# A change to a kernel

A Trainium2 kernel in Tile. Each change is traced through the code before it is run; then its result is given, and at the end why.

## The inputs

From the reference program:

~~~python
D_MODEL = 1024
BATCH = 1
SEQ = 256
DEPTH = 1
CHUNK = 64
N_META = 16
D_MIX = D_MODEL
ATT_W = D_MIX // 2
ATT_HEADS = 4
HEAD_DIM = ATT_W // (2 * ATT_HEADS)
ATT_Q = ATT_HEADS * 2 * HEAD_DIM
ATT_V = ATT_HEADS * 2 * HEAD_DIM
SSM_W = D_MIX - ATT_W
SSM_CG = 16
SSM_G = SSM_W // SSM_CG
SSM_N = 64
IN_COLS = 2 * ATT_Q + ATT_V + SSM_W
N_BUCKETS = 32
MAX_DISTANCE = 128
Q_BLOCK = 128
N_EXPERTS = 32
TOP_K = 4
D_FF = D_MODEL
SWIGLU_LIMIT = 7.0
SWIGLU_ALPHA = 1.702
MOE_BLOCK = 256
LN_EPS = 1e-5
NEG_INF = -1e30
DEEPNORM_ALPHA = (2.0 * DEPTH) ** 0.25
DEEPNORM_BETA = (8.0 * DEPTH) ** -0.25
kernel_name = "hymba_diffattn_s5_moe_deepnorm"
~~~

The reference program's inputs, by name, type and shape:

~~~text
x: float32 [1, 256, 1024]
meta_tokens: float32 [16, 1024]
ln_in_g: float32 [1024]
ln_in_b: float32 [1024]
rel_bias: float32 [32, 4]
w_in: float32 [1, 1024, 2048]
lambda_q1: float32 [1, 64]
lambda_k1: float32 [1, 64]
lambda_q2: float32 [1, 64]
lambda_k2: float32 [1, 64]
subln_g: float32 [1, 128]
a_re: float32 [1, 32, 64]
a_im: float32 [1, 32, 64]
log_step: float32 [1, 32]
b_re: float32 [1, 32, 64, 16]
b_im: float32 [1, 32, 64, 16]
c_re: float32 [1, 32, 16, 64]
c_im: float32 [1, 32, 16, 64]
d_skip: float32 [1, 512]
w_glu: float32 [1, 512, 512]
b_glu: float32 [1, 512]
w_out: float32 [1, 1024, 1024]
ln1_g: float32 [1, 1024]
ln1_b: float32 [1, 1024]
w_router: float32 [1, 1024, 32]
b_router: float32 [1, 32]
w_gate: float32 [1, 32, 1024, 1024]
b_gate: float32 [1, 32, 1024]
w_up: float32 [1, 32, 1024, 1024]
b_up: float32 [1, 32, 1024]
w_down: float32 [1, 32, 1024, 1024]
b_down: float32 [1, 32, 1024]
ln2_g: float32 [1, 1024]
ln2_b: float32 [1, 1024]
~~~

## The kernel

This version passes the check below. Parts that the changes do not touch are left out, as marked.

~~~python
import math
from contextlib import ExitStack
import numpy as np
import concourse.bass as bass
import concourse.tile as tile
from concourse import mybir
from concourse.bass import ds
from concourse._compat import with_exitstack
F32 = mybir.dt.float32
BF = mybir.dt.bfloat16
FR = mybir.dt.float32r
I32 = mybir.dt.int32
AF = mybir.ActivationFunctionType
OP = mybir.AluOpType
AX = mybir.AxisListType
PSUM = bass.MemoryType.PSUM
DRAM = bass.MemoryType.DRAM
D = 1024
NT = 256
NM = 16
NP = NT + NM
NE = 32
ALPHA = 2.0 ** 0.25
EPS = 1e-5
NB = 399
GROUPS = [[("f0", 64), ("f1", 64)], [(6, 64), (28, 32), (27, 32)], [(1, 128)], [(7, 64), (26, 32), (25, 32)],
          [(2, 128)], [(8, 64), (24, 32), (23, 32)], [(0, 128)], [(0, 64), (22, 32), (21, 32)],
          [(9, 64), (20, 32), (19, 32)], [(3, 128)], [(12, 64), (13, 64)], [(4, 128)], [(14, 64), (15, 64)],
          [(5, 128)], [(10, 64), (18, 32), (17, 32)], [(11, 64), (16, 32), (29, 32)]]
ORDER, CAPS, UNITS = [], [], []
for _g, _us in enumerate(GROUPS):
    _o = 0
    for _r, _m in _us:
        if _r not in ORDER:
            ORDER.append(_r)
            CAPS.append(0)
        _t = ORDER.index(_r)
        UNITS.append((_t, _g, _o, CAPS[_t], _m))
        CAPS[_t] += _m
        _o += _m
NG = len(GROUPS)
LOOP_AT = 28
MAGIC = 12582912.0
_SIN = [-1.0 / 6, 1.0 / 120, -1.0 / 5040, 1.0 / 362880, -1.0 / 39916800, 1.0 / 6227020800]
_COS = [-1.0 / 2, 1.0 / 24, -1.0 / 720, 1.0 / 40320, -1.0 / 3628800, 1.0 / 479001600, -1.0 / 87178291200]
_EXP = [1.0, 1.0 / 2, 1.0 / 6, 1.0 / 24, 1.0 / 120, 1.0 / 720, 1.0 / 5040]
PI1, PI2, PI3 = 3.140625, 253.0 / 2 ** 18, 170.0 / 2 ** 26
PI4 = math.pi - PI1 - PI2 - PI3
LAM_INIT = 0.8 - 0.6 * math.exp(-0.3 * 0)
LN2H, LN2L = 0.693359375, -2.12194440054690583e-4
def pap(ap, off, dims):
    return bass.AP(tensor=ap.tensor, offset=ap.offset + off, ap=[list(d) for d in dims])
@with_exitstack
def hybrid_layer(ctx, tc, I, out):
    nc = tc.nc
    V, S, G, T, SP = nc.vector, nc.scalar, nc.gpsimd, nc.tensor, nc.sync
    ctx.enter_context(tc.manual_schedule())
    per = ctx.enter_context(tc.tile_pool(name="per", bufs=1))
    low = ctx.enter_context(tc.tile_pool(name="low", bufs=1, reuse_waits="tile"))
    dram = ctx.enter_context(tc.tile_pool(name="scr", bufs=1, space=DRAM))
    psp = ctx.enter_context(tc.tile_pool(name="ps", bufs=1, space=PSUM))
    PS = psp.tile([128, 8, 512], F32, name="PS")
    bank = [0]
    def nb(n=1):
        b = bank[0]
        if b + n > 8:
            b = 0
        bank[0] = (b + n) % 8
        return b
    def slot(i, shape, name, dt=F32):
        return per.tile(shape, dt, name=name, tag=f"slot{i}")
    HALVED = (0, 2, 5, 8)
    def parts4(i, name, dt=F32):
        if i in HALVED:
            t_ = [slot(f"{i}{c}", [128, 2, D], name, dt) for c in "ab"]
            return [t_[k // 2][:, k % 2] for k in range(4)]
        t_ = slot(i, [128, 4, D], name, dt)
        return [t_[:, k] for k in range(4)]
    def lw(shape, name, dt=F32, tag=None, bufs=None):
        return low.tile(shape, dt, name=name, tag=tag or name, bufs=bufs)
    mid = ExitStack()
    mpool = mid.enter_context(tc.tile_pool(name="mid", bufs=1, side="right", reuse_waits="tile"))
    def mt(shape, name, dt=F32, tag=None):
        return mpool.tile(shape, dt, name=name, tag=tag or name)
    pre = ExitStack()
    pool = pre.enter_context(tc.tile_pool(name="pre", bufs=1, reuse_waits="tile"))
    def pt(shape, name, dt=F32, tag=None, bufs=None):
        return pool.tile(shape, dt, name=name, tag=tag or name, bufs=bufs)
    early = ExitStack()
    epool = early.enter_context(tc.tile_pool(name="early", bufs=1, reuse_waits="tile"))
    def et(shape, name, dt=F32):
        return epool.tile(shape, dt, name=name, tag=name)
    hr = per.tile([128, 2, D], F32, name="hr", tag="hr")
    xs5 = [slot(f"5{c}", [128, 2048], "xs5") for c in "ab"]
    xm = xs5[1][:16, 1024:2048]
    VR = pt([48, 128], "VR")
    VP = et([48, 128], "VP")
    ls = et([48, 2], "ls")
    lam4 = et([128, 4, 64], "lam4")
    def load(dst, name, off, dims):
        return SP.dma_start(dst, pap(I[name], off, dims))
    WIN = {}
    def load_win(name, s, c0, parts):
        n = 8 // parts
        if s in HALVED:
            ts = [slot(f"{s}{c}", [128, 4, 512], "w_" + name) for c in "ab"]
            WIN[name] = [t_[:, k] for t_ in ts for k in range(4)]
        else:
            t_ = slot(s, [128, 8, 512], "w_" + name)
            WIN[name] = [t_[:, k] for k in range(8)]
            ts = [t_[:, j * n:(j + 1) * n] for j in range(parts)]
        for j in range(parts):
            load(ts[j], "w_in", c0 + j * n * 128 * 2048,
                 [[2048, 128], [128 * 2048, n], [1, 512]])
    load(xm, "meta_tokens", 0, [[D, 16], [1, D]])
    load(hr[:, 0, :], "x", 0, [[D, 128], [1, D]])
    load(hr[:, 1, :], "x", 128 * D, [[D, 128], [1, D]])
    load(VR[0:8], "ln_in_g", 0, [[128, 8], [1, 128]])
    load(VR[8:16], "ln_in_b", 0, [[128, 8], [1, 128]])
    load(VP[0:16], "a_re", 0, [[128, 16], [1, 128]])
    load(VP[16:32], "a_im", 0, [[128, 16], [1, 128]])
    load(ls[32:48], "log_step", 0, [[2, 16], [1, 2]])
    for j, n in enumerate(("lambda_q1", "lambda_q2", "lambda_k1", "lambda_k2")):
        load(lam4[:, j, :], n, 0, [[0, 128], [1, 64]])
    load_win("u", 0, 1536, 2)
    eb = slot(6, [128, 4096], "eb")
    bt = eb[:, 3264:3776].rearrange("p (r a c) -> p r a c", r=2, a=16)
    for j, n in enumerate(("b_re", "b_im")):
        load(bt[:, j], n, 0, [[16, 128], [2048, 16], [1, 16]])
    load_win("q", 1, 0, 1)
    ct = et([128, 2, 4, 2, 64], "ct")
    for j, n in enumerate(("c_re", "c_im")):
        for d in range(2):
            load(ct[:, j, :, d], n, 0, [[64, 128], [8192, 4], [1, 64]])
    load(VR[16:20], "b_glu", 0, [[128, 4], [1, 128]])
    load(VR[20:21], "subln_g", 0, [[128, 1], [1, 128]])
    load(VR[21:25], "d_skip", 0, [[128, 4], [1, 128]])
    load(VR[25:33], "ln1_g", 0, [[128, 8], [1, 128]])
    load(VR[33:41], "ln1_b", 0, [[128, 8], [1, 128]])
    rb = et([32, 4], "rb")
    load(rb, "rel_bias", 0, [[4, 32], [1, 4]])
    s8a, s8b = slot("8a", [128, 2048], "s8a"), slot("8b", [128, 2048], "s8b")
    oh = s8b[:32, 1600:1600 + NB]
    load(oh, "bucket_onehot", 0, [[NB, 32], [1, NB]])
    load_win("k", 2, 512, 2)
    load_win("v", 3, 1024, 1)
    idi = et([128, 128], "idi", I32)
    G.iota(idi, pattern=[[1, 128]], base=0, channel_multiplier=-1)
    ident = per.tile([128, 128], F32, name="ident")
    V.tensor_scalar(ident, idi, 0.0, None, op0=OP.is_equal)
    mhalf = per.tile([128, 8], F32, name="mhalf")
    G.memset(mhalf, -0.5)
    AB = slot(4, [128, 2, 16, 4, 2, 16], "AB")
    B0, C0 = (s8a[:, j:j + 1024].rearrange("p (r a g c) -> p r a g c", r=2, a=16, g=2) for j in (0, 1024))
    p1, p2 = (s8b[:, j:j + 544].rearrange("p (r c) -> p r c", r=2) for j in (512, 1056))
    for t_ in (AB, B0, C0):
        x_ = t_.rearrange("p r a t g c -> p (r a t) g c") if t_ is AB else t_.rearrange("p r a g c -> p (r a) g c")
        G.memset(x_[0:64, :, 1], 0.0)
        G.memset(x_[64:128, :, 0], 0.0)
    def rstd_of(dst, var, bias, scale=1.0):
        V.tensor_scalar(dst, var, scale, bias, op0=OP.mult, op1=OP.add)
        G.tensor_tensor(dst, dst, mhalf[:dst.shape[0], :dst.shape[1]], op=OP.pow)
    st = et([128, 3, 2, 6], "st")
    mv = et([128, 3, 2], "mv")
    rs, ng = et([128, 3, 1], "rs"), et([128, 3, 1], "ng")
    rows = [(hr[:, 0, :], 128, 16), (hr[:, 1, :], 128, 144), (xm, 16, 0)]
    def norm_stats(j):
        src, n, _ = rows[j]
        for c in range(2):
            V.bn_stats(st[:n, j, c, :], src[:, c * 512:(c + 1) * 512])
        V.bn_aggr(mv[:n, j], st[:n, j])
        rstd_of(rs[:n, j], mv[:n, j, 1:2], EPS)
    def norm_act(j):
        src, n, _ = rows[j]
        V.scalar_tensor_tensor(ng[:n, j], mv[:n, j, 0:1], -1.0, rs[:n, j], op0=OP.mult, op1=OP.mult)
        S.activation(src, src, AF.Identity, bias=ng[:n, j], scale=rs[:n, j])
    def norm_rows(j):
        src, n, _ = rows[j]
        V.tensor_scalar(src, src, mv[:n, j, 0:1], rs[:n, j], op0=OP.subtract, op1=OP.mult)
    VC = per.tile([128, 96], F32, name="VC")
    hT = mt([128, 8, NP], "hT", tag="hTcat")
    A_RE, A_IM, LS = VC[:, 32:48], VC[:, 48:64], VC[:, 64:80]
    BGLU, DSK = VC[:, 16:20], VC[:, 21:25]
    norm_stats(2)
    norm_stats(0)
    norm_act(2)
    V.tensor_copy(VP[32:48].rearrange("p (a b) -> p a b", a=2), ls[32:48, :, None].to_broadcast([16, 2, 64]))
    norm_act(0)
    norm_stats(1)
    hb = [nb() for _ in range(8)]
    pb = hb[7]
    T.transpose(PS[:, pb, 280:296], VR[0:16], ident[:16, :16])
    def turn(j):
        src, n, o = rows[j]
        for db in range(8):
            T.transpose(PS[:, hb[db], o:o + n], src[:, db * 128:(db + 1) * 128], ident[:n, :n])
    V.tensor_copy(VC[:, 0:16], PS[:, pb, 280:296])
    turn(2)
    T.transpose(PS[:, pb, 304:352], VP, ident[:48, :48])
    turn(0)
    norm_rows(1)
    lt = et([128, 2, 64], "lt")
    V.tensor_tensor(lt, lam4[:, 0:2], lam4[:, 2:4], op=OP.mult)
    V.tensor_reduce(VC[:, 80:82], lt, axis=AX.X, op=OP.add)
    V.tensor_copy(VC[:, 32:80], PS[:, pb, 304:352])
    turn(1)
    def exp_poly(dst, xs, w, nm):
        xc, k, r, p = (et([128, w], f"{nm}{j}") for j in range(4))
        ki = et([128, w], nm + "i", I32)
        V.tensor_scalar(xc, xs, -87.0, 88.0, op0=OP.max, op1=OP.min)
        V.tensor_scalar(k, xc, 1.0 / math.log(2.0), MAGIC, op0=OP.mult, op1=OP.add)
        V.tensor_scalar(k, k, -MAGIC, None, op0=OP.add)
        V.scalar_tensor_tensor(r, k, -LN2H, xc, op0=OP.mult, op1=OP.add)
        V.scalar_tensor_tensor(r, k, -LN2L, r, op0=OP.mult, op1=OP.add)
        V.tensor_scalar(p, r, _EXP[6], None, op0=OP.mult)
        for c in _EXP[5::-1]:
            V.scalar_tensor_tensor(p, p, c, r, op0=OP.add, op1=OP.mult)
        V.tensor_scalar(ki, k, 127.0, 8388608.0, op0=OP.add, op1=OP.mult)
        V.scalar_tensor_tensor(dst, p, 1.0, ki.bitcast(F32), op0=OP.add, op1=OP.mult)
    def cmul(eng, dr, di, ar_, ai_, br_, bi_, u, v):
        eng.tensor_tensor(u, ar_, br_, op=OP.mult)
        eng.tensor_tensor(v, ai_, bi_, op=OP.mult)
        eng.tensor_tensor(dr, u, v, op=OP.subtract)
        eng.tensor_tensor(u, ar_, bi_, op=OP.mult)
        eng.tensor_tensor(v, ai_, br_, op=OP.mult)
        eng.tensor_tensor(di, u, v, op=OP.add)
    for db in range(8):
        if db % 2:
            S.activation(hT[:, db, :], PS[:, hb[db], :NP], AF.Identity, bias=VC[:, 8 + db:9 + db],
# ... lines 230 to 268 left out
    ED = eb[:, :3264].rearrange("p (j a c) -> p j a c", j=3, a=16)
# ... lines 270 to 274 left out
    def rotors(eng, k, ta, tb):
        n = min(2 ** k, 68 - 2 ** k)
        src = ED[:, 0:2, :, 0:n]
        ta, tb = (t_[:, :32 * n].rearrange("p (j a c) -> p j a c", j=2, a=16) for t_ in (ta, tb))
        for dst, fac in ((ta, cs), (tb, sn)):
            for j in range(2):
                eng.tensor_tensor(dst[:, j], src[:, j], fac[:, 1 + k, :, None].to_broadcast([128, 16, n]), op=OP.mult)
        new = ED[:, :, :, 2 ** k:2 ** k + n]
        eng.tensor_tensor(new[:, 0], ta[:, 0], tb[:, 1], op=OP.subtract)
        eng.tensor_tensor(new[:, 1], tb[:, 0], ta[:, 1], op=OP.add)
    for k in range(4):
        rotors(G, k, tq[4], tq[5])
    FW = pt([128, 2, 4, 16], "FW")
    RW = pt([128, 2, 4, 16], "RW")
# ... lines 289 to 311 left out
    def bc16(t_):
        return t_[:, :, None].to_broadcast([128, 16, 16])
    cmul(V, Bb[:, 0], Bb[:, 1], bc16(fr), bc16(fi), bt[:, 0], bt[:, 1], bu, bv)
    def products(ri, src, tab, op, ta, tb):
        def sv(j):
            return src[:, j][:, :, None, :].to_broadcast([128, 16, 4, 16])
        def tv(j):
            return tab[:, j].rearrange("p t a -> p a t")[:, :, :, None].to_broadcast([128, 16, 4, 16])
        V.tensor_tensor(ta, sv(0), tv(ri), op=OP.mult)
        V.tensor_tensor(tb, sv(1), tv(1 - ri), op=OP.mult)
        if op == "r":
            V.tensor_tensor(ta, tb, ta, op=OP.subtract)
        else:
            V.tensor_tensor(ta, ta, tb, op=OP.add if op == "+" else OP.subtract)
    def between_zeros(dst, ri, src):
        for g2 in range(2):
            h = slice(64 * g2, 64 * g2 + 64)
            S.activation(dst[h, ri, :, :, g2], src[h], AF.Copy)
# ... lines 330 to 347 left out
    b = nb()
    T.transpose(PS[:, b, 400:441], VR[0:41], ident[:41, :41])
    T.matmul(PS[:4, b, :NB], rb, oh, start=True, stop=True)
    strip = et([4, NB], "strip")
    S.activation(strip, PS[:4, b, :NB], AF.Copy)
    sd = dram.tile([4, NB], F32, name="sd")
    SP.dma_start(sd, strip)
    sz = dram.tile([128, 4 * NB], F32, name="sz")
# ... lines 356 to 361 left out
    CC = s8b[:, 0:512].rearrange("p (r a c) -> p r a c", r=2, a=16)
    for ri in range(2):
        b = nb()
        for fb in range(4):
            T.transpose(PS[:, b, fb * 128:(fb + 1) * 128], ct[:, ri, fb].rearrange("p d n -> p (d n)"), ident)
        sc = 1.0 if ri == 0 else -1.0
        for g2 in range(2):
# ... lines 369 to 375 left out
    def proj(name, fb, n0):
        b = nb()
        for kb in range(8):
            T.matmul(PS[:, b, :NP - n0], WIN[name][kb][:, fb * 128:(fb + 1) * 128], hT[:, kb, n0:],
                     start=(kb == 0), stop=(kb == 7))
        return PS[:, b, :NP - n0]
# ... lines 382 to 393 left out
    BAT = [slot(f"5{c}", [128, 16, 128], "BAT") for c in "ab"]
    for ri in range(2):
        for a in range(4):
            b = nb()
            for j in range(4):
                T.transpose(PS[:, b, j * 128:(j + 1) * 128],
                            AB[:, ri, 4 * a + j].rearrange("p t g c -> p (t g c)"), ident)
            srcv = PS[:, b].rearrange("p (j c) -> p j c", j=4)
            if a % 2:
# ... lines 403 to 410 left out
    def output_matrices(ri):
        products(ri, CC, FW, "+r"[ri], tmc[ri], pw)
        between_zeros(AB, ri, tmc[ri])
    MG = slot(1, [128, 2, 2048], "MG")
    load(MG[:, 1, :], "w_glu", 0, [[512, 128], [128 * 512, 4], [1, 512]])
    ML = MG[:, 0, :].rearrange("p (f q c) -> p f q c", f=4, q=4)
    WG = MG[:, 1, :].rearrange("p (k f) -> p k f", k=4)
    G.memset(MG[:, 0, :], 0.0)
    def residual_rows(n):
        for _ in range(n):
            i, h, j = rr_todo.pop(0)
            hf = hr[:, i, h * 512:(h + 1) * 512]
            V.tensor_tensor(hf, hf, bc[:, j, h * 512:(h + 1) * 512], op=(OP.mult, OP.add)[j])
    rr_todo = [(i, h, j) for i in range(2) for h in range(2) for j in range(2)]
    def rows_of(kb):
        a = 256 * (kb // 2) + kb % 2
        return slice(a, a + 255, 2)
    ring = [(9, 0), (6, 0), (6, 1), (3, 0), (3, 1), (4, 0), (4, 1), (2, 0), (8, 0), (2, 1), (8, 1), (1, 0), (1, 1),
            (5, 0), (0, 0), (5, 1), (0, 1), (7, 0), (7, 1)]
    NR = len(ring)
# ... lines 431 to 440 left out
    def chunk(c):
        t, w, j = stream[c]
        i, half = ring[c % NR]
        if i not in RT:
            if i == 7:
                t_ = npools["b"].tile([128, 4, D], F32, name="wx", tag="slot7")
# ... lines 447 to 469 left out
    def load_to(n):
        while nload[0] < min(n, len(stream)):
            chunk(nload[0])
            nload[0] += 1
    load_to(1)
    def split_w(j, s_, l_, ks):
        if j not in W_HI:
            W_HI[j], W_LO[j] = parts4(s_, "wh", FR), parts4(l_, "wl", FR)
        for k in ks:
            S.activation(W_HI[j][k], W_OUT[j][k], AF.Copy)
        for k in ks:
            V.tensor_sub(W_LO[j][k], W_OUT[j][k], W_HI[j][k].bitcast(F32))
    XS, VB = {}, {}
    def states_a(fb):
        vb = nb(2)
        for ri in range(2):
            for j in range(4):
                P = 4 * fb + j
                T.matmul(PS[:, vb + ri, j * 68:(j + 1) * 68], BAT[ri][:, P], u4[:, P, :], start=True, stop=True)
        VB[fb] = PS[:, vb:vb + 2, :272]
    def states_b(fb):
# ... lines 491 to 493 left out
        def b2(t_):
            return t_[:, None, :].to_broadcast([128, 2, 272])
# ... lines 496 to 505 left out
        X = pt([128, 2, 4, 68], "X", bufs=4)
# ... lines 507 to 509 left out
    PW, SC = {}, {}
# ... lines 511 to 527 left out
    def scores_b(h, i):
        s_, sm_, r_, nk = SC[h, i]
        V.reciprocal(r_, sm_)
        V.tensor_mul(r_[:, 1:2], r_[:, 1:2], lam)
        V.tensor_scalar(s_[:, 1, :nk], s_[:, 1, :nk], r_[:, 1:2], None, op0=OP.mult)
        w = aw[i][:, h]
        PW[h, i] = w
        V.scalar_tensor_tensor(w[:, :nk], s_[:, 0, :nk], r_[:, 0:1], s_[:, 1, :nk], op0=OP.mult, op1=OP.subtract)
    def values(h):
        vT = lw([128, NP], "vT", bufs=2)
        S.activation(vT, proj("v", h, 0), AF.Copy)
        return vT
    def value_rows(h, vT):
        b = nb()
        for blk, n in ((0, 128), (1, 128), (2, 16)):
            T.transpose(PS[:n, b, blk * 128:blk * 128 + 128], vT[:, blk * 128:blk * 128 + n], ident)
        S.activation(vr[:, 0:2, h * 128:(h + 1) * 128], PS[:, b, 0:256].rearrange("p (a e) -> p a e", a=2), AF.Copy)
        S.activation(vr[:16, 2, h * 128:(h + 1) * 128], PS[:16, b, 256:384], AF.Copy)
# ... lines 546 to 570 left out
    W_HI, W_LO, W_OUT = {}, {}, {}
# ... lines 572 to 586 left out
    lpool = late.enter_context(tc.tile_pool(name="late", bufs=1, reuse_waits="tile"))
    def lt_(shape, name, tag=None, bufs=None):
        return lpool.tile(shape, F32, name=name, tag=tag or name, bufs=bufs)
    kb_ = nb()
    for fb in range(4):
        for j in range(4):
            P = 4 * fb + j
# ... lines 594 to 603 left out
    for q in range(4):
        V.tensor_copy(m32[32 * q:32 * q + 32], ident[32 * q:32 * q + 32, 32 * q:32 * q + 32])
    for fb in range(4):
        V.tensor_scalar(Dm[:, fb], m32, DSK[:, fb:fb + 1], None, op0=OP.mult)
    def lag_b():
        KS = lt_([128, 4, 128], "KS", tag="y0")
        S.activation(KS, PS[:, kb_].rearrange("p (f c) -> p f c", f=4), AF.Copy)
        V.tensor_add(KS[:, :, 0:32], KS[:, :, 0:32], Dm)
        for j in range(4):
            for t in range(4):
                dst = ML[32 * t:32 * t + 32, :, j, 32 * t:128]
                srcv = KS[32 * j:32 * j + 32, :, 0:128 - 32 * t]
                if t < 2:
                    V.tensor_copy(dst, srcv)
                else:
                    S.activation(dst, srcv, AF.Copy)
# ... lines 620 to 640 left out
    OB, ON = {}, {}
    def av_a(i, between=None):
# ... lines 643 to 645 left out
        for h in range(4):
            tb = nb()
            for blk, n in blks:
                T.transpose(PS[:n, tb, blk * 128:blk * 128 + 128], PW[h, i][:, blk * 128:blk * 128 + n], ident)
            wT = lt_([128, 3, 128], "wT", bufs=2)
            S.activation(wT[:, :nf], PS[:, tb, :nf * 128].rearrange("p (a q) -> p a q", a=nf), AF.Copy)
# ... lines 652 to 663 left out
    def av_mm(i, h, wT, ob, blks, nf):
        for blk, n in blks:
            T.matmul(PS[:, ob, h * 128:(h + 1) * 128], wT[:n, blk], vr[:n, blk, h * 128:(h + 1) * 128],
                     start=(blk == 0), stop=(blk == nf))
    def av_b(i):
        ob = OB[i]
        ss = lt_([128, 4], "ss")
        on = lt_([128, 4, 128], "on")
        for h in range(4):
            S.activation(on[:, h], PS[:, ob, h * 128:(h + 1) * 128], AF.Square, accum_out=ss[:, h:h + 1])
        rstd_of(ss, ss, EPS, 1.0 / 128)
        V.tensor_tensor(on, PS[:, ob].rearrange("p (h e) -> p h e", h=4), ss[:, :, None].to_broadcast([128, 4, 128]),
                        op=OP.mult)
        ON[i] = on
    def av_c(i):
        b = nb()
        for h in range(4):
            T.transpose(PS[:, b, h * 128:(h + 1) * 128], ON[i][:, h], ident)
        srcv, c_ = PS[:, b].rearrange("p (h e) -> p h e", h=4), slice(i * 128, (i + 1) * 128)
        V.tensor_scalar(cat[:, 0:4, c_], srcv, subg, None, op0=OP.mult)
        V.scalar_tensor_tensor(cl[0][:, :, c_], srcv, subg, cat[:, 0:4, c_].bitcast(F32), op0=OP.mult, op1=OP.subtract)
    gy = pt([128, 4, NT], "gy", tag="qT")
    YT, HY = {}, {}
    def out_a(fb):
        b = nb()
        for j in range(4):
            P = 4 * fb + j
# ... lines 691 to 699 left out
    def out_b(f2):
        b = nb()
        for f in range(2):
            for t in range(4):
                T.transpose(PS[:, b, f * 256 + t * 64:f * 256 + t * 64 + 64],
                            YT[2 * f2 + f][:, t * 128:(t + 1) * 128], ident[:64, :64])
        hy, ya = (lt_([128, 2, 4, 64], f"y{j}") for j in range(2))
        S.activation(hy, PS[:, b].rearrange("p (f t c) -> p f t c", f=2, t=4), AF.Copy)
# ... lines 708 to 710 left out
        S.activation(ya, ya, AF.Tanh, scale=2.0 * math.sqrt(2.0 / math.pi))
        HY[f2] = hy, ya
    def out_c(f2):
        hy, ya = HY[f2]
        for f in range(2):
            V.scalar_tensor_tensor(gy[:, 2 * f2 + f].rearrange("p (c t) -> p t c", t=4), ya[:, f], 1.0, hy[:, f],
                                   op0=OP.add, op1=OP.mult)
# ... lines 718 to 735 left out
    def mix(i, kbs, fs=(0, 1)):
        for f in fs:
            for kb in kbs:
                o, q, k, c_ = PS[:, mb + 2 * i + f, :], kb // 4, kb % 4, slice(i * 128, (i + 1) * 128)
                f_ = slice(f * 512, (f + 1) * 512)
                T.matmul(o, cat[:, kb, c_], W_HI[q][k][:, f_], start=(kb == 0), stop=False)
                T.matmul(o, cat[:, kb, c_], W_LO[q][k][:, f_], start=False, stop=False)
                T.matmul(o, cl[q][:, k, c_], W_HI[q][k][:, f_], start=False, stop=(kb == 7))
    B96 = lw([96, 3, D], "B96", BF, tag="vr")
    def split_bias():
        bp = lw([96, D], "bp", BF, tag="sw")
        bq = lw([96, 2, D], "bq", BF, tag="aw1")
        S.activation(bp, bf, AF.Copy)
        V.tensor_sub(bf, bf, bp)
        S.activation(bq[:, 0], bf, AF.Copy)
        V.tensor_sub(bq[:, 1], bf, bq[:, 0])
        for p, src in enumerate((bp, bq[:, 0], bq[:, 1])):
            for j in range(3):
                V.tensor_copy(B96[32 * p:32 * p + 32, j], src[32 * j:32 * j + 32])
# ... lines 755 to 773 left out
    moe = ExitStack()
    wp = moe.enter_context(tc.tile_pool(name="moe", bufs=1, reuse_waits="tile"))
    def wt(shape, name, dt=F32, tag=None, bufs=None):
        return wp.tile(shape, dt, name=name, tag=tag or name, bufs=bufs)
    OH = {0: (wt([128, 2, 128], "ohp", bufs=2), wt([128, 2, 128], "gop"))}
    rps = [wt([128, 128], "rp", tag="gt", bufs=3) for _ in range(2)]
    PMs, Gs = wt([128, 2, NE], "PMs"), wt([128, 2, NE], "Gs")
    jp, io = wt([128, 128], "jp", I32, tag="tabi"), wt([128, 128], "io")
# ... lines 782 to 787 left out
    EI = wt([1, NE], "EI", I32)
    ks, Pm = wt([32, 4], "ks"), wt([32, NE], "Pm")
    kr, cm = wt([32, NE], "kr"), wt([32, NE], "cm")
    SI = {}
# ... lines 792 to 802 left out
    for q in range(3):
        V.tensor_copy(P96[32 * q:32 * q + 32, 0:2], ident[32 * q:32 * q + 32, 32 * q:32 * q + 2])
    for q in range(4):
        V.tensor_copy(s32[32 * q:32 * q + 32], ident[32 * q:32 * q + 32, 32 * q:32 * q + 32])
    def selector(t, eng):
        m = max(u[4] for u in UNITS if u[0] == t)
        if t not in SI:
            SI[t] = wt([96, 128], "si", BF, bufs=3)
        eng.tensor_copy(SI[t][:, :m], P96[:, t:t + 1].to_broadcast([96, m]))
    TB = {}
# ... lines 813 to 829 left out
    def turn1(i):
        TB[i] = nb(2)
        for db in range(8):
            T.transpose(PS[:, TB[i] + db // 4, (db % 4) * 128:(db % 4) * 128 + 128],
                        hr[:, i, db * 128:(db + 1) * 128], ident)
    def affine1(i, h, eng):
        hf = hr[:, i, h * 512:(h + 1) * 512]
        eng.tensor_tensor(hf, hf, bc1[0][:, h * 512:(h + 1) * 512], op=OP.mult)
        eng.tensor_tensor(hf, hf, bc1[1][:, h * 512:(h + 1) * 512], op=OP.add)
    RB = {}
    def route_a(i):
        b = RB[i] = nb()
        for db in range(8):
            srcv = PS[:, TB[i] + db // 4, (db % 4) * 128:(db % 4) * 128 + 128]
            g_, b_ = VC[:, 80 + db:81 + db], VC[:, 88 + db:89 + db]
            if i == 0 or db % 2:
                S.activation(h1T[:, db], srcv, AF.Identity, bias=b_, scale=g_)
            else:
                V.tensor_scalar(h1T[:, db], srcv, g_, b_, op0=OP.mult, op1=OP.add)
        for kb in range(8):
            q = kb % 4
            T.matmul(PS[32 * q:32 * q + 32, b, :128], wr[:, kb], h1T[:, kb], start=(kb < 4), stop=(kb >= 4))
    def route_b(i):
        b = RB[i]
        rp = rps[i]
        S.activation(rp, PS[:, b, :128], AF.Copy)
        T.matmul(PS[:, b, 128:160], rp, s32, start=True, stop=True)
    def route_c(i):
        V.tensor_tensor(lg[:, i], PS[:, RB[i], 128:160], brb, op=OP.add)
        V.max(m8[:, i], lg[:, i])
        V.tensor_scalar(nm1[:, i:i + 1], m8[:, i, 0:1], -1.0, None, op0=OP.mult)
        V.memset(m8[:, i, 4:8], 3e38)
        V.match_replace(rep[:, i], m8[:, i], lg[:, i], -3e38)
        V.tensor_scalar(Mb[:, i], rep[:, i], -1e38, None, op0=OP.is_lt)
        V.tensor_scalar(M_[:, i], rep[:, i], -1e38, None, op0=OP.is_lt)
        S.activation(ev[:, i], lg[:, i], AF.Exp, bias=nm1[:, i:i + 1])
    def places(i):
        b = nb()
        if i:
            T.matmul(PS[:, b, :NE], one, Mb[:, 0], start=True, stop=False)
        T.matmul(PS[:, b, :NE], tri, Mb[:, i], start=(i == 0), stop=True)
        V.scalar_tensor_tensor(PM[:, i], M_[:, i], -4096.0, PS[:, b, :NE], op0=OP.mult, op1=OP.add)
    def gates(i):
        V.scalar_tensor_tensor(Gt[:, i], ev[:, i], 1.0, M_[:, i], op0=OP.mult, op1=OP.mult,
                               accum_out=sm1[:, i:i + 1])
        V.reciprocal(sm1[:, i:i + 1], sm1[:, i:i + 1])
        V.tensor_scalar(Gt[:, i], Gt[:, i], sm1[:, i:i + 1], None, op0=OP.mult)
# ... lines 877 to 888 left out
    npools["b"] = tail.enter_context(tc.tile_pool(name="moeb", bufs=1, side="right", reuse_waits="tile"))
    acc = npools["b"].tile([128, 2, D], F32, name="acc", tag="acc")
# ... lines 891 to 906 left out
    RV, CO, KR = rk[:, 0:NE], rk[:, NE:NE + 3], rk[:, NE + 3:2 * NE + 3]
# ... lines 908 to 910 left out
    def sort_a():
        b = 7
        for i in range(2):
            T.matmul(PS[:, b, 0:NE], one, Mb[:, i], start=(i == 0), stop=(i == 1))
        for i in range(2):
            T.matmul(PS[:NE, b, 64:65], Mb[:, i], one[:, 0:1], start=(i == 0), stop=(i == 1))
        V.scalar_tensor_tensor(kr, PS[:NE, b, 0:NE], 32.0, KR[:NE], op0=OP.mult, op1=OP.add)
        V.tensor_copy(ks[:, 0:1], PS[:NE, b, 64:65])
        V.scalar_tensor_tensor(ks[:, 1:2], ks[:, 0:1], 32.0, CO[:NE, 0:1], op0=OP.mult, op1=OP.add)
        V.tensor_scalar(cm[:, 2:], kr[:, 2:], ks[:, 1:2], 0.0, op0=OP.is_gt, op1=OP.add, accum_out=ks[:, 2:3])
        V.tensor_add(ks[:, 2:3], ks[:, 2:3], CO[:NE, 1:2])
        V.tensor_scalar(Pm, RV[:NE], ks[:, 2:3], None, op0=OP.is_equal)
    def experts_by_position():
        T.matmul(PS[:1, 7, 96:128], CO[:NE, 2:3], Pm, start=True, stop=True)
        V.tensor_copy(EI, PS[:1, 7, 96:128])
    def sort_b():
        for i in range(2):
            for j, src in enumerate((PM, Gt)):
                T.transpose(PS[:NE, 4, (2 * j + i) * 128:(2 * j + i) * 128 + 128], src[:, i], ident)
        V.tensor_copy(tp, PS[:NE, 4].rearrange("p (a c) -> p a c", a=4))
    def sort_c():
        for a in range(4):
            T.matmul(PS[:, 5, a * 32:a * 32 + 32], tp[:, a], Pm, start=True, stop=True)
        V.tensor_copy(PMs, PS[:, 5, 0:64].rearrange("p (a c) -> p a c", a=2))
        V.tensor_copy(Gs, PS[:, 5, 64:128].rearrange("p (a c) -> p a c", a=2))
        for q in range(3):
            V.tensor_copy(P96[32 * q:32 * q + 32, 2:], Pm[:, 2:])
    tabi = wt([1, 2, 64], "tabi", I32)
    nover = wt([1, 1], "nover", I32)
    def list_overflow():
# ... lines 941 to 946 left out
        at = wt([128, 8], "at")
        vb = wt([128, 1], "vb", BF)
        V.tensor_copy(at[:, 0:2], PS[:, 7, 128:130])
        THR, POS = rk[:, 2 * NE + 3:2 * NE + 4], rk[:, 2 * NE + 4:2 * NE + 5]
# ... lines 951 to 964 left out
    def linb(n):
        b = lin[0]
        if b + n > 4:
            b = 0
        lin[0] = (b + n) % 4
        return b
    GT, XG, YC, GC = {}, {}, {}, {}
    def onehots(g, pm, gg, eng, parts=(0, 1)):
        if g not in OH:
            OH[g] = wt([128, 2, 128], "ohp", bufs=2), wt([128, 2, 128], "gop")
        for part in parts:
            dst = OH[g][part]
            for u in group_units[g]:
                t, _, o, s0, m = UNITS[u]
                for i in range(2):
                    iv = io[:, s0:s0 + m] if s0 + m <= 128 else io[:, 0:m]
                    pc = pm[:, i, t:t + 1]
                    if s0 + m > 128:
                        sh = wt([128, 1], "sh", bufs=4)
                        eng.tensor_scalar(sh, pc, -float(s0), None, op0=OP.add)
                        pc = sh
                    if part:
                        eng.tensor_scalar(dst[:, i, o:o + m], iv, pc, gg[:, i, t:t + 1], op0=OP.is_equal, op1=OP.mult)
                    else:
                        eng.tensor_scalar(dst[:, i, o:o + m], iv, pc, None, op0=OP.is_equal)
    def token_cols(xg, oh_, n, hs=(0, 1)):
        for h in hs:
            for k in range(4):
                db = 4 * h + k
                for i in range(2):
                    T.matmul(PS[:, 4 + h, k * 128:k * 128 + n], hr[:, i, rows_of(db)],
                             oh_[:, i, :n], start=(i == 0), stop=(i == 1))
            srcv = PS[:, 4 + h].rearrange("p (a t) -> p a t", a=4)[:, :, :n]
            if h:
                S.activation(xg[:, 4:8, :n], srcv, AF.Copy)
            else:
                V.tensor_copy(xg[:, 0:4, :n], srcv)
    def gate_rows(go, n):
        for i in range(2):
            T.transpose(PS[:n, 6, i * 128:i * 128 + 128], go[:, i, :n], ident)
        gt = wt([128, 256], "gt", bufs=3)
        S.activation(gt[:n], PS[:n, 6, :256], AF.Copy)
        return gt
    def places_and_gates(g, go, n):
        for i in range(2):
            T.transpose(PS[:n, 6, i * 128:i * 128 + 128], go[:, i, :n], ident)
        GT[g], GC[g] = wt([128, 256], "gt", FR, bufs=3), wt([128, 1], "gc1", bufs=3)
        V.tensor_scalar(GT[g][:n], PS[:n, 6, :256], 0.0, None, op0=OP.is_gt)
        S.activation(PS[:n, 6, :256], PS[:n, 6, :256], AF.Copy, accum_out=GC[g][:n])
    def gather(g):
        XG[g] = wt([128, 8, 128], "xgp", tag=f"xg{int(g == TWICE)}")
        n = sum(m for _, m in GROUPS[g])
        token_cols(XG[g], OH[g][0], n)
        if g == NG - 1:
            GT[g] = gate_rows(OH[g][1], n)
        else:
            places_and_gates(g, OH[g][1], n)
    def linear(sel, w, wk, xT, m, between=None):
        nf = 128 // m
        n = 512 if nf <= 2 else 256
        nbk = 2 if nf == 1 else 1
        b = linb(nbk)
        for f in range(1024 // n):
            o = PS[(f % nf) * m:(f % nf) * m + m, b + f // nf, :n]
            T.matmul(o, sel[:, :m], B96[:, w, f * n:f * n + n], start=True, stop=False)
        for kb in range(8):
            if between and kb in between:
                between[kb]()
            c = wk(kb)
            for f in range(1024 // n):
                T.matmul(PS[(f % nf) * m:(f % nf) * m + m, b + f // nf, :n], xT(kb),
                         c[:, f * n:f * n + n], start=False, stop=(kb == 7))
        return PS[:, b:b + nbk, :n]
    def in_place(t, w):
        return lambda kb: CH[place[t, w, kb // 2]][:, kb % 2]
    gk = {64: 1, 32: 0}
    def gate_act(r_, m, g):
        if m == 128:
            YC[g] = YC2[:, g % 2]
            g_ = YC[g].rearrange("p (a c) -> p a c", a=2)
        else:
            g_ = {64: G64, 32: G32}[m][:, gk[m]:gk[m] + 1]
            gk[m] ^= 1
        V.tensor_scalar(g_, r_, 7.0, None, op0=OP.min)
        S.activation(r_, g_, AF.Sigmoid, scale=1.702)
        V.tensor_tensor(g_, g_, r_, op=OP.mult)
        return g_
    def up_act(r_, g_):
        V.tensor_scalar(r_, r_, 7.0, -7.0, op0=OP.min, op1=OP.max)
        V.scalar_tensor_tensor(g_, r_, 1.0, g_, op0=OP.add, op1=OP.mult)
    def transposed(u_, m):
        nf = 128 // m
        for a in range(u_.shape[1]):
            nk = u_.shape[2] // 128
            b = 6 + misc[0]
            misc[0] ^= 1
            for k in range(nk):
                T.transpose(PS[:, b, k * 128:k * 128 + 128], u_[:, a, rows_of(k)], ident)
            V.tensor_copy(yT[:, 4 * a:4 * a + nk], PS[:, b, :nk * 128].rearrange("p (k s) -> p k s", k=nk))
        if m == 128:
            return lambda kb: yT[:, kb]
        q = 8 // nf
        return lambda kb: yT[:, kb % q, (kb // q) * m:(kb // q) * m + m]
    def unfold(dst, o, r_, m):
        if m == 128:
            S.activation(dst.rearrange("p (a c) -> p a c", a=2), r_, AF.Copy)
        else:
            n = r_.shape[2]
            for f in range(128 // m):
                d_, s_ = dst[o:o + m, f * n:f * n + n], r_[f * m:f * m + m, 0]
                if f % 2:
                    V.tensor_copy(d_, s_)
                else:
                    S.activation(d_, s_, AF.Copy)
    def add_rows(gt, yc, n):
        for i in range(2):
            for h in range(2):
                b = 4 + h
                T.matmul(PS[:, b], gt[:n, i * 128:(i + 1) * 128], yc[:n, h * 512:(h + 1) * 512], start=True, stop=True)
                V.tensor_tensor(acc[:, i, h * 512:(h + 1) * 512], PS[:, b], acc[:, i, h * 512:(h + 1) * 512], op=OP.add)
    ACT, inside, YT_OF, pending = {}, {}, {}, []
    yT = None
    def unit_in(u, w):
        t, g, o, s0, m = UNITS[u]
        xg = XG[g]
        r_ = linear(SI[t], w, in_place(t, w), lambda kb: xg[:, kb, o:o + m], m, inside.get((t, w)))
        if w == 0:
            ACT[u] = gate_act(r_, m, g)
        else:
            up_act(r_, ACT[u])
    def turn_early(u):
        YT_OF[u] = transposed(ACT.pop(u), UNITS[u][4])
    def unit_out(u):
        t, g, o, s0, m = UNITS[u]
        r_ = linear(SI[t], 2, in_place(t, 2), YT_OF.pop(u) if u in YT_OF else transposed(ACT.pop(u), m), m)
        if g not in YC:
            YC[g] = YC2[:, g % 2]
        unfold(YC[g], o, r_, m)
    def combine(g):
        n = sum(m for _, m in GROUPS[g])
        hi = wt([128, D], "hi", FR, tag=f"xg{int(g not in (TWICE - 2, TWICE - 1))}")
        S.activation(hi[:n], YC[g][:n], AF.Identity, scale=GC[g][:n])
        V.scalar_tensor_tensor(lo[:n], YC[g][:n], GC[g][:n], hi[:n].bitcast(F32), op0=OP.mult, op1=OP.subtract)
        pending.append((g, n, hi))
    def sum_pending():
        while pending:
            scatter(*pending.pop(0))
    def scatter(g, n, hi):
        for i in range(2):
            for h in range(2):
                for j, part in enumerate((hi, lo)):
                    T.matmul(PS[:, 4 + 2 * i + h], GT[g][:n, i * 128:(i + 1) * 128], part[:n, h * 512:(h + 1) * 512],
                             start=(j == 0), stop=(j == 1))
        for i in range(2):
            V.tensor_tensor(acc[:, i].rearrange("p (h c) -> p h c", h=2), PS[:, 4 + 2 * i:6 + 2 * i],
                            acc[:, i].rearrange("p (h c) -> p h c", h=2), op=OP.add)
    def overflow():
        n = nc.values_load(nover[0:1, 0:1], min_val=0, max_val=64)
        with tc.For_i(0, n) as i:
            m = 64
            e = SP.value_load(tabi[0:1, 1, ds(i, 1)], min_val=0, max_val=NE - 1)
            t = V.value_load(tabi[0:1, 0, ds(i, 1)], min_val=0, max_val=NE - 1)
            pc, gc = wt([128, 2], "pc"), wt([128, 2], "gc")
            th = wt([128, 1], "th")
            V.tensor_copy(th, tabs[:, 1, ds(i, 1)])
            V.tensor_copy(pc, PMs[:, :, ds(t, 1)].rearrange("p a b -> p (a b)"))
            V.tensor_copy(gc, Gs[:, :, ds(t, 1)].rearrange("p a b -> p (a b)"))
            V.tensor_scalar(pc, pc, th, None, op0=OP.subtract)
            sel = wt([96, 128], "si", BF, bufs=3)
            V.tensor_copy(sel[:, :m], P96[:, ds(t, 1)].to_broadcast([96, m]))
            oh_, go = wt([128, 2, 128], "ohp", bufs=2), wt([128, 2, 128], "gop")
            for a in range(2):
                V.tensor_scalar(oh_[:, a, :m], io[:, :m], pc[:, a:a + 1], None, op0=OP.is_equal)
                V.tensor_scalar(go[:, a, :m], io[:, :m], pc[:, a:a + 1], gc[:, a:a + 1], op0=OP.is_equal, op1=OP.mult)
            xg = wt([128, 8, 128], "xgp", tag="xg1")
            token_cols(xg, oh_, m)
            gt = gate_rows(go, m)
            def streamed(w):
                tiles = {}
                def get(kb):
                    tiles[kb] = YC2[:, kb % 2]
                    src = I[("w_gate", "w_up", "w_down")[w]]
                    j = kb // 2
                    two = src[0][ds(e, 1), j * 256:(j + 1) * 256, :].rearrange("o (p k) f -> p (o k f)", p=128)
                    SP.dma_start(tiles[kb], two[:, kb % 2 * D:(kb % 2 + 1) * D])
                    return tiles[kb]
                return get
            g_ = gate_act(linear(sel, 0, streamed(0), lambda kb: xg[:, kb, :m], m), m, None)
            up_act(linear(sel, 1, streamed(1), lambda kb: xg[:, kb, :m], m), g_)
            r_ = linear(sel, 2, streamed(2), transposed(g_, m), m)
            yc = YC2[:, 0]
            unfold(yc, 0, r_, m)
            add_rows(gt, yc, m)
    group_units = [[u for u in range(len(UNITS)) if UNITS[u][1] == g] for g in range(NG)]
    pos_units = {t: [u for u in range(len(UNITS)) if UNITS[u][0] == t] for t in range(NE)}
    first_pos = [min(u[0] for u in UNITS if u[1] == g) for g in range(NG)]
    last_pos = [max(u[0] for u in UNITS if u[1] == g) for g in range(NG)]
    def prepare(g, eng):
        onehots(g, PMs, Gs, eng)
        gather(g)
        if g == NG - 1:
            m = GROUPS[g][-1][1]
            for i in range(2):
                T.transpose(PS[:m, 6, i * 128:i * 128 + 128], OH[g][1][:, i, 128 - m:], ident)
            GT[NG] = wt([128, 256], "gt", bufs=3)
            S.activation(GT[NG][:m], PS[:m, 6, :256], AF.Copy)
    def out_pos(t):
        for u in pos_units[t]:
            unit_out(u)
        for g in range(NG):
            if last_pos[g] == t:
                combine(g)
        if t == LOOP_AT:
            sum_pending()
            overflow()
        load_to(place[t, 2, 3] + 1 + NR)
    def first_done():
        sort_b()
        nonlocal yT
        yT = lw([128, 8, 128], "yT", tag="as")
        for i in range(2):
            G.tensor_scalar(acc[:, i], hr[:, i], ALPHA, None, op0=OP.mult)
    def rest_of_first():
        sort_c()
        places_and_gates(0, OH[0][1], n0)
    between = {(0, 0): first_done, (0, 1): rest_of_first, (1, 0): list_overflow}
    TWICE = [g for g in range(NG) if first_pos[g] == last_pos[g - 1]][0]
    XG[0] = wt([128, 8, 128], "xgp", tag="xg0")
    lo = slot("9b", [128, D], "lo", FR)
    n0 = sum(m for _, m in GROUPS[0])
    onehots(0, PM, Gt, V, (0,))
    affine1(1, 1, V)
    sort_a()
    token_cols(XG[0], OH[0][0], n0, (0,))
    experts_by_position()
    def second_half():
        token_cols(XG[0], OH[0][0], n0, (1,))
        gates(0)
        gates(1)
        onehots(0, PM, Gt, V, (1,))
    def so_far(i, h, b):
        T.matmul(PS[:, b], ident, acc[:, i, h * 512:(h + 1) * 512], start=True, stop=False)
    inside[0, 0] = {4: second_half}
    def earlier_units(i, h, b):
        g, o = NG - 1, UNITS[-1][2]
        T.matmul(PS[:, b], GT[g][:o, i * 128:(i + 1) * 128], YC[g][:o, h * 512:(h + 1) * 512], start=False, stop=False)
    rows_ = [(0, 0, 4), (0, 1, 5), (1, 0, 2), (1, 1, 3)]
    inside[NE - 1, 0] = {2 * j: lambda j=j: so_far(*rows_[j]) for j in range(4)}
    inside[NE - 1, 1] = {2 * j: lambda j=j: earlier_units(*rows_[j]) for j in range(4)}
    for t in range(NE):
        if 2 <= t + 1 < NE:
            selector(t + 1, G)
        if t == NE - 1:
            out_pos(t - 1)
            lin[0] = 0
        for w in range(2):
            if t and w and t < NE - 1:
                inside[t, w] = {2: sum_pending}
            for u in pos_units[t]:
                if t and w and u == pos_units[t][-1] and t < NE - 1:
                    inside[t, w][4] = lambda: turn_early(pos_units[t - 1][0])
                unit_in(u, w)
            if (t, w) in between:
                between[t, w]()
            n = place[t, w, 3] + 1 + NR
            load_to(min(n, place[LOOP_AT, 2, 3] + 1 + 4) if t == LOOP_AT + 1 else n)
        for g in range(1, NG):
            if first_pos[g] == t + 1:
                prepare(g, G)
        if 0 < t < NE - 1:
            out_pos(t - 1)
        if t == LOOP_AT + 1:
            bc2 = per.tile([128, 2, D], F32, name="bc2", tag="hr")
            load(bc2[:, 0, :], "ln2_g", 0, [[0, 128], [1, D]])
            load(bc2[:, 1, :], "ln2_b", 0, [[0, 128], [1, D]])
            m = GROUPS[-1][-1][1]
            GL = YC2[:, NG % 2].rearrange("p (f c) -> p f c", f=4)
            G.memset(GL, 0.0)
            for f in range(128 // m):
                S.activation(GL[f * m:f * m + m, f], GT[NG][:m], AF.Copy)
    (u_,) = pos_units[NE - 1]
    t, g, o, _, m = UNITS[u_]
    lin[0] = 0
    r_ = linear(SI[t], 2, in_place(t, 2), transposed(ACT.pop(u_), m), m)
    n = r_.shape[2]
    yf = G32[:, gk[32]]
    V.tensor_copy(yf, r_[:, 0])
    for i, h, b in rows_:
        for f in range(2 * h, 2 * h + 2):
            T.matmul(PS[:, b, f % 2 * n:f % 2 * n + n], GL[:, f, i * 128:(i + 1) * 128], yf, start=False,
                     stop=(f % 2 == 1))
    st = [[wt(x_, f"f{k}", bufs=2) for k, x_ in enumerate(([128, 2, 6], [128, 2], [128, 1], [128, 1]))] for _ in range(2)]
    ps = [[PS[:, b] for i_, _, b in rows_ if i_ == i] for i in range(2)]
    os_ = [[acc[:, i, h * 512:(h + 1) * 512] for h in range(2)] for i in range(2)]
    ln_g, ln_b = ([bc2[:, j, h * 512:(h + 1) * 512] for h in range(2)] for j in range(2))
    def stats(i):
        s1, m1, r1, _ = st[i]
        for h in range(2):
            V.bn_stats(s1[:, h], ps[i][h])
        V.bn_aggr(m1, s1)
        rstd_of(r1, m1[:, 1:2], EPS)
    def centre(i, h):
        V.scalar_tensor_tensor(os_[i][h], ps[i][h], st[i][1][:, 0:1], ln_g[h], op0=OP.subtract, op1=OP.mult)
    def finish(i, h):
        V.scalar_tensor_tensor(os_[i][h], os_[i][h], st[i][2], ln_b[h], op0=OP.mult, op1=OP.add)
    def store(i, h):
        SP.dma_start(pap(out, i * 128 * D + h * 512, [[D, 128], [1, 512]]), os_[i][h])
    stats(0)
    centre(0, 0)
    _, m1, r1, ng = st[0]
    V.scalar_tensor_tensor(ng, m1[:, 0:1], -1.0, r1, op0=OP.mult, op1=OP.mult)
    S.activation(os_[0][1], ps[0][1], AF.Identity, bias=ng, scale=r1)
    G.tensor_tensor(os_[0][1], os_[0][1], ln_g[1], op=OP.mult)
    finish(0, 0)
    store(0, 0)
    stats(1)
    G.tensor_tensor(os_[0][1], os_[0][1], ln_b[1], op=OP.add)
    store(0, 1)
    centre(1, 0)
    centre(1, 1)
    for h in range(2):
        finish(1, h)
        store(1, h)
    tail.close()
    moe.close()
def bucket_onehot():
    m = np.zeros((32, NB), np.float32)
    lo = [0, 1, 2, 3, 4, 5, 6, 7, 8, 12, 16, 23, 32, 46, 64, 91]
    for s in range(NB):
        d = s - 271
        n = abs(d)
        m[max(j for j in range(16) if n >= lo[j]) + (16 if d > 0 else 0), s] = 1.0
    return m
def order_table():
    e = np.arange(NE)
    m = np.zeros((128, 2 * NE + 5), np.float32)
    m[:, :NE] = [100 + int(r[1]) if isinstance(r, str) else r for r in ORDER]
    m[:NE, NE] = np.where(e < 2, 1e6, 31 - e)
    m[:NE, NE + 1] = np.where(e < 2, 100 + e, 0)
    m[:NE, NE + 2] = e
    m[:, NE + 3:2 * NE + 3] = 31 - e
    m[:, 2 * NE + 3] = [CAPS[p % NE] + 64 * (p // NE) for p in range(128)]
    m[:, 2 * NE + 4] = np.arange(128) % NE
    return m
_INS = ["x", "meta_tokens", "ln_in_g", "ln_in_b", "rel_bias", "w_in", "lambda_q1", "lambda_k1", "lambda_q2",
        "lambda_k2", "subln_g", "a_re", "a_im", "log_step", "b_re", "b_im", "c_re", "c_im", "d_skip", "w_glu",
        "b_glu", "w_out", "ln1_g", "ln1_b", "w_router", "b_router", "w_gate", "b_gate", "w_up", "b_up",
        "w_down", "b_down", "ln2_g", "ln2_b"]
def layout(inputs):
    arrays = {n: np.ascontiguousarray(inputs[n]) for n in _INS}
    arrays["bucket_onehot"] = bucket_onehot()
    arrays["order_table"] = order_table()
    return arrays
def kernel(**inputs):
    import concourse.bacc as bacc
    from concourse.bass_utils import run_bass_kernel_spmd
    nc = bacc.Bacc("TRN2", target_bir_lowering=False, num_devices=1, dynamic_dma_scratch_size=256)
    arrays = {f"in_{n}": a for n, a in layout(inputs).items()}
    I = {n[3:]: nc.dram_tensor(n, a.shape, mybir.dt.from_np(a.dtype), kind="ExternalInput").ap()
         for n, a in arrays.items()}
    out = nc.dram_tensor("out", (1, NT, D), F32, kind="ExternalOutput").ap()
    with tile.TileContext(nc) as tc:
        hybrid_layer(tc, I, out)
    r = run_bass_kernel_spmd(nc, [arrays], core_ids=[0])
    return r.results[0]["out"]
~~~

## The check

Each version is built for the chip and then run in the instruction-level simulator with its race detector on. The run must end, and the outputs must be finite and agree with the reference within bounds. A version can fail by a data race, a semaphore race, a deadlock, NaN or inf, wrong values, a read of memory that it has not written, or a refusal by the build. The simulator fills memory that was never written with NaN and refuses most reads of bytes that still belong to an earlier tile. Tile gives a tile its slot at its first write; tiles of one tag take their slots in the order in which the code first writes them, while other ready work may be reordered; a deadlock over slots is found when the kernel is built. The race detector takes semaphore waits and drains, with what follows from them, as order. Queue order serves between TensorE's matmuls and transposes, except in the row-tile case below; on another engine it does not order a compute instruction's write after an earlier compute instruction's read, whatever the distance. It also counts as data races, when nothing orders them, two engines on one PSUM bank and 32-partition quadrant, reads included; two matmuls from different row tiles of one tiling mode into one bank and quadrant; and two Pool instructions in which different Q7 cores both read or both write the same 16 partitions, the cores being counted from each operand's start partition. A wait on an engine's compute instruction covers its earlier compute instructions. Most reads of SBUF or PSUM bytes last written under another tensor's name are refused, padding included.

## Change 1, to the kernel above

~~~diff
--- before.py
+++ after.py
@@ -24,9 +24,9 @@
 EPS = 1e-5
 NB = 399
 GROUPS = [[("f0", 64), ("f1", 64)], [(6, 64), (28, 32), (27, 32)], [(1, 128)], [(7, 64), (26, 32), (25, 32)],
-          [(2, 128)], [(8, 64), (24, 32), (23, 32)], [(0, 128)], [(0, 64), (22, 32), (21, 32)],
-          [(9, 64), (20, 32), (19, 32)], [(3, 128)], [(12, 64), (13, 64)], [(4, 128)], [(14, 64), (15, 64)],
-          [(5, 128)], [(10, 64), (18, 32), (17, 32)], [(11, 64), (16, 32), (29, 32)]]
+          [(4, 128)], [(9, 64), (20, 32), (19, 32)], [(0, 128)], [(0, 64), (22, 32), (21, 32)],
+          [(12, 64), (13, 64)], [(14, 64), (15, 64)], [(2, 128)], [(8, 64), (24, 32), (23, 32)], [(5, 128)],
+          [(10, 64), (18, 32), (17, 32)], [(3, 128)], [(11, 64), (16, 32), (29, 32)]]
 ORDER, CAPS, UNITS = [], [], []
 for _g, _us in enumerate(GROUPS):
     _o = 0
@@ -1162,12 +1162,12 @@
     def prepare(g, eng):
         onehots(g, PMs, Gs, eng)
         gather(g)
-        if g == NG - 1:
-            m = GROUPS[g][-1][1]
-            for i in range(2):
-                T.transpose(PS[:m, 6, i * 128:i * 128 + 128], OH[g][1][:, i, 128 - m:], ident)
-            GT[NG] = wt([128, 256], "gt", bufs=3)
-            S.activation(GT[NG][:m], PS[:m, 6, :256], AF.Copy)
+    def last_gates():
+        m = GROUPS[-1][-1][1]
+        for i in range(2):
+            T.transpose(PS[:m, 6, i * 128:i * 128 + 128], OH[NG - 1][1][:, i, 128 - m:], ident)
+        GT[NG] = wt([128, 256], "gt", bufs=3)
+        S.activation(GT[NG][:m], PS[:m, 6, :256], AF.Copy)
     def out_pos(t):
         for u in pos_units[t]:
             unit_out(u)
@@ -1231,6 +1231,8 @@
         for g in range(1, NG):
             if first_pos[g] == t + 1:
                 prepare(g, G)
+        if t == LOOP_AT + 1:
+            last_gates()
         if 0 < t < NE - 1:
             out_pos(t - 1)
         if t == LOOP_AT + 1:
~~~

### Trace

1. The diff, hunk by hunk.
   - Hunk 1 permutes `GROUPS` from index 4 on. It therefore alters `ORDER`, `CAPS`, `UNITS`, `first_pos` and `last_pos`, and through them the timing of tags `xg0`, `xg1`, `gt`, `gc1`, `ohp`, `gop` and of `YC2`, `G64`, `G32`, `lo`.
   - Hunk 2 takes the `GT[NG]` block out of `prepare` and makes it `last_gates()`. It touches PSUM bank 6, partitions 0–31, one `gt` tile and a read of `OH[NG - 1][1]` (tag `gop`).
   - Hunk 3 calls `last_gates()` at `t == LOOP_AT + 1` (29), after the prepares and before `out_pos(28)`.

2. The new positions by hand. f0, f1 = 0, 1; ranks 6, 28, 27 = 2–4; 1 = 5; 7, 26, 25 = 6–8; 4 = 9; 9, 20, 19 = 10–12; 0 = 13 (128 in g6, 64 in g7); 22, 21 = 14, 15; 12, 13 = 16, 17; 14, 15 = 18, 19; 2 = 20; 8, 24, 23 = 21–23; 5 = 24; 10, 18, 17 = 25–27; 3 = 28; 11, 16, 29 = 29–31. That is 32 names, each once. Each rank keeps its old capacity, and every group sums to 128.
   - `order_table` builds ranks and thresholds from `ORDER` and `CAPS`, so the table follows. `TWICE` still has one solution, g7 (`first_pos[7] = 13 = last_pos[6]`).

3. Does any table still assume old positions? Among the printed constants are `e < 2` (f0, f1, still first), `LOOP_AT = 28`, `UNITS[-1]` (rank 29, m 32, offset 96, as before) and `(u_,) = pos_units[NE - 1]` (position 31 has one unit). Each still holds. `stream` is left out, as is the body of `chunk`. The printed use is by position, `place[t, w, ...]`, and positions still run 0 to 31. `list_overflow` is partly left out and nothing is rested on it.

4. Tag `gt`, bufs 3. `GT[g]` is made in `prepare(g)` at the end of t = `first_pos[g] - 1` (`GT[0]` in `rest_of_first`), and, up to g13, last read by `scatter` from `inside[t, w] = {2: sum_pending}` at t = `last_pos[g] + 2`. A fourth allocation therefore needs `last_pos[g-3] <= first_pos[g] - 3`.
   - g3: 1 ≤ 3. g8: 12 ≤ 13. g10: 15 ≤ 17. g11: 17 ≤ 18. g13: 20 ≤ 22. g14: 23 ≤ 25. g15: 24 ≤ 26. All hold.
   - `GT[NG]` needs the slot of g13. `last_pos[13]` is 27, so `combine(13)` runs in `out_pos(27)` at t = 28 and its scatter at t = 29, w = 1, kb = 2. With the old call in `prepare(15)` at t = 28, the tiles of g13, g14 and g15 would all have been live. At its new place `last_gates` comes after that scatter in code order, so the slot is released by an earlier instruction.
   - Next comes the overflow's `gate_rows`, which needs g14's slot. `out_pos(28)` runs `combine(14)`, then `sum_pending()`, then `overflow()`, so g14 is released first. g15, NG and the loop's tile make three, with no cycle.

5. Tag `gop` has one buffer. Is `OH[15][1]` still intact at t = 29? After `prepare(15)` at t = 28 the next `gop` tile is `go` inside `overflow()`, called from `out_pos(28)` after `last_gates`. The read precedes the rewrite in code, and Tile generates the wait of the VectorE write on the transposes.

6. Operands of `last_gates`. `OH[NG - 1][1][:, i, 128 - m:]` is [128, 32] and its transpose fills `PS[:32, 6, i*128:i*128+128]`; all of `OH[15][1]` was written because units 64 + 32 + 32 cover 128 columns. The activation writes `GT[NG][:32]`, and the later readers use `GT[NG][:m]`, so no unwritten row is read.
   - Bank 6 neighbours: `scatter(13)` used banks 4–7 at kb 2, and `turn_early(28)` uses 6 and 7 at kb 4 with `V.tensor_copy` readers. Could TensorE overwrite a bank still being read? `PS` is one Tile tile and same-bank accesses of two engines are serialized, which matters because the Trainium skill's PSUM page says the hardware does not arbitrate such collisions.

7. `xg0`/`xg1`. For g other than 7 and 8, `XG[g]` in `xg0` replaces `XG[g-1]` after the last `unit_in` of that group. `hi` of g5 and g6 goes in `xg0`, written at t = 13 and 14 and scattered at 14 and 15; `XG[8]` follows at the end of t = 15. `XG[7]` in `xg1` lives to t = 15, and `hi(7)` is written in `xg1` at t = 16.
   - Close pairs: `combine(9)` at t = 20, scatter at t = 21 kb 2, `combine(10)` at the end of t = 21. Likewise g11/g12 at 24/25 and g13/g14 at 28/29. `hi` and `lo` are each consumed before being rewritten. The loop's `xgp` in `xg1` comes after `sum_pending` consumed `hi(14)`.

8. `YC2[:, g % 2]`. A 128 unit writes it already in `gate_act` at t = `first_pos`. g10 at 20: g8 combined at t = 18. g12 at 24: g10 combined at t = 21. g14 at 28: g12 combined at t = 25. g4 at 9: g2 combined at t = 6. Other groups write at `first_pos + 1`: g9 at 19 against g7 at 16, g11 at 22 against g9 at 20, g13 at 26 against g11 at 24.
   - Position 28 is now a 128 unit holding its activations in `YC2[:, 0]` while the overflow overwrites both halves. Is anything of it needed after? `turn_early(28)` moved it to `yT`, `unit_out(28)` consumed `yT`, `combine(14)` and `sum_pending` consumed `YC[14]`, all before `overflow()`. `YC[15]` is first written at t = 30, and `GL` takes `YC2[:, 0]` after the loop.

9. `G64`/`G32`. Positions 16–19 are four 64-column units in a row. At `unit_in(18)` the slot of 16 is reused; `out_pos(16)` ran at t = 17. In the overflow, `ACT` of position 29 holds one `G64` half and `gk[64]` has flipped, so the loop takes the other. `yf` takes the half of position 30, whose output ran at t = 31 before the last `unit_in`.

10. `si` (bufs 3) and `sh` (bufs 4) go by position; the only unit with `s0 + m > 128` is still rank 0's second, at position 13. PSUM banks 0–3 through `linb` are reset at t = 31 as before, so `so_far` on banks 2 and 3 does not meet the linears on 0 and 1. No pool grows.

11. Weighing. No printed line gives a fault. The riskiest access is `GT[NG]` taking the third `gt` slot; it is closed by `sum_pending` at kb 2 of t = 29 standing before `last_gates()`. The remaining risk is in left-out lines such as `stream`, and in the different order of sums, a rounding effect. The forecast is a pass.

Verdict before the run: it passes the check (chance of passing: 88 in 100).

### Result

The version passed the check. It also gave the right result on a Trainium2 chip.

## Why change 1 passed

A near version deadlocked:

~~~text
DeadlockException: Deadlock detected!
Tile gt_5602 (needed by I-5603, InstActivation from kernel.py::1170) is waiting for a slot of tag 'gt' (without tag= or offset=, a tile's tag is its name) of pool 'moe' (bufs=3); all of that tag's slots are held by gt_5034, gt_5452, gt_5598.
If the tiles on a line above must be live at the same time, raise bufs= for their tag or give some of them another tag.
  line 1326, in kernel: with tile.TileContext(nc) as tc:
~~~

From that version to this one:

~~~diff
--- before.py
+++ after.py
@@ -1163,10 +1163,10 @@
         onehots(g, PMs, Gs, eng)
         gather(g)
-        if g == NG - 1:
-            m = GROUPS[g][-1][1]
-            for i in range(2):
-                T.transpose(PS[:m, 6, i * 128:i * 128 + 128], OH[g][1][:, i, 128 - m:], ident)
-            GT[NG] = wt([128, 256], "gt", bufs=3)
-            S.activation(GT[NG][:m], PS[:m, 6, :256], AF.Copy)
+    def last_gates():
+        m = GROUPS[-1][-1][1]
+        for i in range(2):
+            T.transpose(PS[:m, 6, i * 128:i * 128 + 128], OH[NG - 1][1][:, i, 128 - m:], ident)
+        GT[NG] = wt([128, 256], "gt", bufs=3)
+        S.activation(GT[NG][:m], PS[:m, 6, :256], AF.Copy)
     def out_pos(t):
         for u in pos_units[t]:
@@ -1232,4 +1232,6 @@
             if first_pos[g] == t + 1:
                 prepare(g, G)
+        if t == LOOP_AT + 1:
+            last_gates()
         if 0 < t < NE - 1:
             out_pos(t - 1)
~~~

The tightest place is tag `gt`, `bufs=3`, where one more tile, `GT[NG]`, joins those of g13, g14 and g15.

In the new order g13 is `[(10, 64), (18, 32), (17, 32)]`, positions 25–27. Its `combine` runs in `out_pos(27)` at t = 28, and `scatter`, the last reader of `GT[13]`, runs from `inside[t, w] = {2: sum_pending}` at t = 29, w = 1.

The near version wrote `GT[NG]` inside `prepare(15)`, at the end of t = 28 and before `out_pos(27)`. The build then refused: `gt_5602`, needed by the activation I-5603, waits while `gt_5034`, `gt_5452` and `gt_5598` hold every slot; in the order of the writes these are the tiles of g13, g14 and g15. The release of g13 stood later in the code than the write that needed it.

Calling `last_gates()` at `t == LOOP_AT + 1` puts that write after the scatter of g13. The later `gate_rows` tile of the overflow loop is served by `sum_pending()` standing before `overflow()`, which frees g14.

In the kernel before the change the block sat in `prepare` safely, because g13 was `[(5, 128)]`, position 25 alone, scattered at t = 27.

The deciding rule, three slots and, under `tc.manual_schedule()`, a fourth write that must not stand on its engine ahead of work that the release needs (here `combine(13)`'s activation on ScalarE), comes from the code and the message.

The trace in hindsight. The forecast was right. Step 4 decided it: it counted g13, g14 and g15 as live under "the old call in `prepare(15)` at t = 28", which is the near version's deadlock, and placed the scatter at t = 29, w = 1, kb = 2. Recounted, the positions, the seven `gt` inequalities and those left unlisted, and the `xg`, `YC2` and `G64` turns all hold.



Step 3 left `stream` and the left-out parts of `chunk` and `list_overflow` unseen (the first lines of `chunk` are printed, though the step calls its body left out), and step 11 left the changed order of sums open; the simulator pass and the right result on the chip settle both for these inputs. Tag `gc1` was named in step 1 and not followed; each `GC[g]` is last read in `combine(g)`, earlier than `GT[g]`.

To carry over. When work groups are reordered around a tag with few slots under `tc.manual_schedule()`, recount for each allocation whether the last reader of the oldest live tile stands earlier in the code, or at least needs nothing that an engine issues behind the new tile's first write, including one-off extra tiles such as `GT[NG]`.
